# A change to a kernel

A Trainium2 kernel in raw Bass. Each change is traced through the code before it is run; then its result is given, and at the end why.

## The inputs

From the reference program:

~~~python
D_MODEL = 1024
BATCH = 1
SEQ = 512
DEPTH = 1
DEC_BATCH = 8
DEC_SEQ = 8
PAST_LEN = 1024
PAGE_SIZE = 128
SSM_WIDTH = D_MODEL // 2
SSM_GROUP = 16
SSM_GROUPS = SSM_WIDTH // SSM_GROUP
SSM_STATE = 64
N_HEADS = 8
N_KV_HEADS = 2
Q_PER_KV = N_HEADS // N_KV_HEADS
HEAD_DIM = 64
ATTN_WIDTH = N_HEADS * HEAD_DIM
KV_WIDTH = N_KV_HEADS * HEAD_DIM
WINDOW = 128
ROPE_DIM = HEAD_DIM // 4
ROPE_THETA = 500000.0
SPLITS = [SSM_WIDTH, SSM_WIDTH + ATTN_WIDTH, SSM_WIDTH + ATTN_WIDTH + KV_WIDTH,
          SSM_WIDTH + ATTN_WIDTH + 2 * KV_WIDTH, SSM_WIDTH + ATTN_WIDTH + 2 * KV_WIDTH + D_MODEL]
IN_WIDTH = SSM_WIDTH + ATTN_WIDTH + 2 * KV_WIDTH + 2 * D_MODEL
PEER_HEADS = 8
PEER_KEYS = 128
PEER_EXPERTS = PEER_KEYS * PEER_KEYS
PEER_KEY_DIM = 128
PEER_HALF = PEER_KEY_DIM // 2
PEER_TOPK = 16
PEER_BLOCK = 128
ALPHA = (2.0 * DEPTH) ** 0.25
BETA = (8.0 * DEPTH) ** -0.25
LN_EPS = 1e-5
NEG_INF = -1e30
kernel_name = "hybrid_s5_swa_peer_deepnorm_step"
~~~

The reference program's inputs, by name, type and shape:

~~~text
x_prompt: float32 [1, 512, 1024]
x_sample: float32 [8, 8, 1024]
cache_k_win: float32 [1, 8, 128, 2, 64]
cache_v_win: float32 [1, 8, 128, 2, 64]
state_ssm_re: float32 [1, 8, 32, 64]
state_ssm_im: float32 [1, 8, 32, 64]
w_in: float32 [1, 1024, 3328]
b_in: float32 [1, 3328]
ssm_a_re: float32 [1, 32, 64]
ssm_a_im: float32 [1, 32, 64]
ssm_log_dt: float32 [1, 32]
ssm_b_re: float32 [1, 32, 64, 16]
ssm_b_im: float32 [1, 32, 64, 16]
ssm_c_re: float32 [1, 32, 16, 64]
ssm_c_im: float32 [1, 32, 16, 64]
ssm_d: float32 [1, 512]
w_glu: float32 [1, 512, 2048]
b_glu: float32 [1, 2048]
attn_sinks: float32 [1, 8]
w_attn_up: float32 [1, 512, 1024]
w_out: float32 [1, 1024, 1024]
ln1_g: float32 [1, 1024]
ln1_b: float32 [1, 1024]
peer_wq: float32 [1, 1024, 1024]
peer_k1: float32 [1, 8, 128, 64]
peer_k2: float32 [1, 8, 128, 64]
peer_u: float32 [1, 16384, 1024]
peer_v: float32 [1, 16384, 1024]
ln2_g: float32 [1, 1024]
ln2_b: float32 [1, 1024]
~~~

## The kernel

This version passes the check below. Parts that the changes do not touch are left out, as marked.

~~~python
import math
from contextlib import ExitStack
import numpy as np
import concourse.bass as bass
from concourse import mybir
F32, U32 = mybir.dt.float32, mybir.dt.uint32
ALU, ACT = mybir.AluOpType, mybir.ActivationFunctionType
AX = mybir.AxisListType.X
DM, SEQ, NSEQ, STEP, PAST = 1024, 512, 8, 8, 1024
SSM, G, GC, NS = 512, 32, 16, 64
NH, NKV, HD, WIN, ROPE = 8, 2, 64, 128, 16
HP = NH // NKV
NE, KEYS, TOPK, HALF = 16384, 128, 16, 64
# ... lines 14 to 20 left out
COLS = [(0, 192), (192, 384)]
FIRST = 24
ORDER = [1, 0, 2, 3, 4]
PIECES = 8
GATHER, DENSE = [1, 0, 2], [3, 4]
SELECT = [1, 3, 4, 0, 2]
DT, D0 = 128 * len(DENSE), 320
CHUNKS = NE // 128
SLOT_BASE = {1: 0, 0: 128, 2: 192}
NQ = 128 + 64 + 128
STEP_SLOTS = 4
ACT_LAG, GATE_LAG, DIAG_LAG, ADD_LAG = 5, 6, 7, 8
V_LAG = 4
DIAGS = 8
# ... lines 35 to 41 stand in the diff
          ("h0", 2 * GP * NSEQ), ("dskip", G * GC), ("masks", 2 * (WIN + 64)), ("rope", 5 * ROPE), ("bgs", 8), ("bga", 8), ("bglu", 16),
          ("sinkp", NH), ("sinks", NKV), ("iota", TOPK), ("bqkv", 768)]
SM, _c = {}, 0
for _n, _w in _SMALL:
    SM[_n] = (_c, _c + _w)
    _c += _w
SMC = _c
def n_slots(t):
    return 64 if t == 0 else 128
def tile_of(q):
# ... lines 52 to 57 stand in the diff
         ("s", 0, 1), ("gates", 0, 4), ("gates", 0, 5), ("pv", 0, 1), ("gates", 0, 6), ("gates", 0, 7), ("y", 0), ("y", 1), ("ht",)]
    s += [("merge", 0, m) for m in range(8)]
    s += [("wo", 1), ("wo", 0), ("xt", 1), ("xt", 0)] + [("wq", 0, h) for h in range(4)] + [("sc", 1, 0)]
    s += [("wq", 0, h) for h in range(4, 8)]
    s += [("top", 1, h) for h in range(4)] + [("sc", 1, 1), ("choose", 1, 0)]
    def selection(t):
        return [[("sc", t, 0), ("sc", t, 1), ("top", t, 0)] if t > 2 else [("sc", t, 0), ("top", t, 0)]] + \
            [[("top", t, h)] for h in (1, 2, 3)] + [[("choose", t, 0)]] + \
            [([] if t > 2 or h > 4 else [("sc", t, 1)]) + [("top", t, h)] for h in range(4, 8)] + \
            [[("choose", t, 1)] + ([("gt", t)] if t in DENSE else [("fold",)] if t == 0 else [])]
    first = [[("top", 1, h)] for h in range(4, 8)] + [[("choose", 1, 1)]]
# ... lines 69 to 82 stand in the diff
            entry += hots[:take]
# ... lines 84 to 89 stand in the diff
        while q < pre and q * total <= at * pre:
            s.append(("slot", q))
# ... lines 92 to 110 stand in the diff
        s.append(("v", c))
        if q == end and ("final", 2) not in s:
            s.append(("final", 2))
    assert q == end and not late
    return s + [("final", t) for t in DENSE]
def item_jobs(item):
    k, a, ad = item[0], item[1:], "AD"
# ... lines 118 to 169 left out
class Plan:
    def __init__(self):
        self.items = schedule()
        self.filled, self.drained, self.before, self.bank = {}, {}, {}, {}
# ... lines 174 to 176 left out
        last, n, counts, turn, hot_turn, kinds = {}, 0, {"D": 0, "A": 0, "S": 0, "V": 0}, 0, 0, {}
        for at, item in enumerate(self.items):
            kinds[item[0]] = kinds.get(item[0], 0) + 1
            self.index[item] = kinds[item[0]]
            for key, who, pieces in item_jobs(item):
                if key[0] == "po":
                    bank = 6 + key[2]
                elif key[0] in ("tr", "h"):
                    bank = 5 if key[0] == "tr" else 4
                elif key[0] == "va":
                    bank = 2 * DENSE.index(key[1]) + key[2]
                elif key[0] == "v":
                    bank = None
# ... lines 190 to 196 stand in the diff
                    bank, turn = turn % 4, turn + 1
                n += key[0] != "va"
                self.filled[key], self.bank[key] = n, bank
                if who:
                    counts[who] += 1
                    self.drained[key] = who, counts[who]
                    self.before[key] = last.get(bank)
                    last[bank] = self.drained[key]
# ... lines 205 to 213 left out
def hybrid_step(nc, io):
# ... lines 215 to 217 left out
    for i, p in enumerate(pieces):
        slot = i % PIECES if i < len(plan.pieces) else TABLE_SLOTS[(i - len(plan.pieces)) % len(TABLE_SLOTS)]
# ... lines 220 to 224 left out
    with ctx:
        def sb(name, shape, dt=F32):
            return ctx.enter_context(nc.sbuf_tensor(name, shape, dt))
        def sem(name):
            return ctx.enter_context(nc.semaphore(name))
# ... lines 230 to 241 left out
        def s(name, *dims):
            a, b = SM[name]
            v = small[:, a:b]
            if len(dims) == 2:
                v = v.rearrange("p (a b) -> p a b", a=dims[0])
            if len(dims) == 3:
                v = v.rearrange("p (a b c) -> p a b c", a=dims[0], b=dims[1])
            return v
        def view(at, *dims):
            v = R[:, at:at + math.prod(dims)]
            if len(dims) == 2:
                v = v.rearrange("p (a b) -> p a b", a=dims[0])
            if len(dims) == 3:
                v = v.rearrange("p (a b c) -> p a b c", a=dims[0], b=dims[1])
            if len(dims) == 4:
                v = v.rearrange("p (a b c d) -> p a b c d", a=dims[0], b=dims[1], c=dims[2])
            return v
# ... lines 259 to 276 left out
        oTg = [view(4352, 4, 192), view(26240, 4, 384)]
        kT, rt = view(31008, TOK), view(31584, 4, 10, 8)
        Pg, Psm = [view(2304, 4, 2 * WIN), view(27776, 4, 2 * WIN)], view(2304, 4, WIN + 64)
        PTg = [view(3328, 2, 4, 128), view(28800, 2, 4, 128)]
# ... lines 281 to 286 stand in the diff
        q2B = [view(31488, 384)] + [wring[:, 2 * ((h - 1) // 2), 384 * ((h - 1) % 2):384 * ((h - 1) % 2) + 384] for h in range(1, NH)]
        def q2T(t, h):
            if t > 1:
# ... lines 290 to 292 left out
        x1 = [view(a, DM) for a in (0, 1024, 15104, 16128, 17152)]
        ring_u = [view(5888 + 1024 * i, DM) for i in range(U_RING)]
# ... lines 295 to 302 left out
        A = [hgT[:, 2 + i, 192:192 + DT] for i in range(2)]
        gates = [view(23296 + GROUP * DT * i, DT // BLOCK, GROUP, BLOCK) for i in range(2)]
# ... lines 305 to 310 left out
        top = view(2816, NH, TOPK)
        posf, ef = view(2944, 2, NH * TOPK), view(3200, 2, NH * TOPK)
        gts, gtf = view(3456, 2, 128), view(3712, 64)
        hdot, hact, aact = view(3776, 2, 128), view(4032, 2, 128), view(4288, 2, 128)
# ... lines 315 to 318 left out
        bank = [ctx.enter_context(nc.psum_tensor(f"bank{i}", [128, 512], F32)) for i in range(8)]
        filled = sem("bank_filled")
        drained = {"D": sem("bank_drained_by_vector"), "A": sem("bank_drained_by_scalar"), "S": sem("scores_read_by_vector"),
                   "V": sem("dense_sums_read_by_vector")}
# ... lines 323 to 347 left out
        g_u = [sem(f"u_rows_in{i}") for i in range(len(ring_u))]
        g_v = [sem(f"v_rows_in{i}") for i in range(len(ring_v))]
        dots, v_used, v_used_d = sem("u_dot_done"), sem("v_rows_used"), sem("v_rows_used_by_vector")
        act_s, a_s, diag_s = sem("gelu_ready"), sem("activation_ready"), sem("diagonal_ready")
        y_s, y_out = sem("y_tile_ready"), sem("y_stored")
        kv_out, ssm_out, win_out = sem("kv_stored"), sem("ssm_stored"), sem("cached_window_stored")
        block = ctx.enter_context(nc.Block())
        def wait_item(eng, item):
            f, d, a, sc = plan.passed[item]
            eng.wait_ge(filled, f)
            eng.wait_ge(drained["D"], d)
            eng.wait_ge(drained["A"], a)
            if sc:
                eng.wait_ge(drained["S"], sc)
        def group(t):
            return int(t > 1)
        def set_of(t):
            return GATHER.index(t) % 2
# ... lines 366 to 369 left out
        on_dve = [weighed_by_vector(q) for q in range(NQ)]
        by_dve = [sum(on_dve[:q + 1]) for q in range(NQ)]
        by_pe = [q + 1 - by_dve[q] for q in range(NQ)]
        def wait_v_used(eng, q):
            eng.wait_ge(v_used_d if on_dve[q] else v_used, by_dve[q] if on_dve[q] else by_pe[q])
        def load_gates(eng, g):
            eng.dma_start(gates[g % 2].rearrange("p b c t -> p b (c t)"),
                          gates_out[:, :, GROUP * g:GROUP * g + GROUP, :].rearrange("b p c t -> p b (c t)")).then_inc(g_in[g % 2], 16)
        @block.sync
        def _(sp):
            xv = io["xT"].rearrange("(k p) n -> p k n", p=128)
            sp.dma_start(xT[:, :, 0:192], xv[:, :, 0:192]).then_inc(xT_in, 16)
            for i, p in enumerate(pieces):
                if i == 1:
                    sp.dma_start(xT[:, :, 192:TOK], xv[:, :, 192:TOK]).then_inc(xT2_in, 16)
# ... lines 385 to 391 stand in the diff
                        sp.dma_start(x1[t][0:tn, :], io["x"][t0:t0 + tn, :]).then_inc(x2_in, 16)
                if p[0] in ("du", "dv"):
                    c = p[1]
                    sp.dma_start(wring[:, slot_of[p], :], io["pu" if p[0] == "du" else "pv"][128 * c:128 * c + 128, :]).then_inc(w_here[slot_of[p]], 16)
                else:
                    sp.dma_start(wring[:, slot_of[p], :], io["w"][i]).then_inc(w_here[slot_of[p]], 16)
                if i == len(plan.pieces) + len(TABLE_SLOTS) - 1:
                    for k in range(2):
                        sp.wait_ge(g_out[k], 16 * (DT // BLOCK // 2))
                    load_gates(sp, 0)
                    load_gates(sp, 1)
                if p[0] == "du" and p[1] >= 2 * GROUP - 3 and (p[1] + 3) % GROUP == 0 and p[1] + 3 < CHUNKS:
                    g = (p[1] + 3) // GROUP
                    sp.wait_ge(dense_s, GROUP * (g - 1))
                    load_gates(sp, g)
        @block.gpsimd
        def _(pool):
# ... lines 409 to 420 left out
            wait_item(pool, ("ws",))
# ... lines 422 to 442 left out
            nc.gpsimd.tensor_tensor(st1, st1, st2, ALU.add).then_inc(pstep, 1)
            pool.wait_ge(pstep, steps + 4)
            nc.gpsimd.tensor_tensor(fin[:, :, :, 1:1 + NSEQ], st1, Wst[:, :, :, 0:NSEQ], ALU.add).then_inc(later_states, 1)
            pool.wait_ge(later_states, 2)
            pool.dma_start(io["ssm"], fin[:, :, :, :].rearrange("p a b c -> p (a b c)")).then_inc(ssm_out, 16)
            for t in GROUPS[0]:
                t0, tn = TILES[t]
                pool.dma_start(x1[t][0:tn, :], io["x"][t0:t0 + tn, :]).then_inc(x_in, 16)
            wait_item(pool, ("merge", 0, 7))
            pool.dma_start(ln1, io["lnp"].rearrange("p (a b) -> p a b", a=4)[:, 0:2, :]).then_inc(ln_in, 16)
            wait_item(pool, ("ht",))
# ... lines 454 to 456 left out
            def u_row(q):
                k, ind = place(q)
                if q == 128:
                    pool.wait_ge(fold_in, 16 * 5)
                elif k == 0 or k == 64:
                    pool.wait_ge(idx_s, 2 * SELECT.index(tile_of(q)) + (2 if k else 1))
                if q >= U_RING:
                    pool.wait_ge(dots, q - U_RING + 1)
                pool.indirect_dma_start(ring_u[q % U_RING], None, io["pu"],
                                        bass.IndirectOffsetOnAxis(ind[:, k:k + 1], 0)).then_inc(g_u[q % U_RING], 16)
            def v_row(q):
                k, ind = place(q)
                if q >= V_RING:
# ... lines 470 to 483 stand in the diff
            def enter(key):
                if plan.before[key]:
                    who, n = plan.before[key]
                    pe.wait_ge(drained[who], n)
                return bank[plan.bank[key]]
            def after(key):
                who, n = plan.drained[key]
# ... lines 491 to 494 left out
            mm, tr = nc.tensor.matmul, nc.tensor.transpose
# ... lines 496 to 669 left out
            def do_wo(t):
# ... lines 671 to 678 left out
            def do_xt(t):
                tn = TILES[t][1]
                pe.wait_ge(x1_s, plan.index[("wo", t)])
# ... lines 682 to 687 left out
            def do_wq(g, h):
# ... lines 689 to 695 left out
            def do_sc(t, i):
                g, tn = group(t), TILES[t][1]
                after(("wq", g, 4 * i + 2))
                after(("wq", g, 4 * i + 3))
                k12 = s("k12", NH, KEYS)
                for side in range(2):
                    rows = slice(64 * side, 64 * side + 64)
                    b = enter(("sc", t, side, i))
                    for h in range(4):
# ... lines 705 to 713 stand in the diff
                d = by_pe[j] - 1
                pe.wait_ge(diag_s, d + 1)
                pe.wait_ge(g_v[j % V_RING], 16 * (j // V_RING + 1))
                for hf in range(2):
# ... lines 718 to 723 stand in the diff
                    mm(bank[6 + hf][:, :], ident, acc[:, 512 * hf:512 * hf + 512], start=False, stop=True).then_inc(filled, 1)
            def do_gt(t):
                pe.wait_ge(idx_s, 2 * SELECT.index(t) + 2)
                b = enter(("gt", t))
                for i, of in enumerate((ef[:, 0, :], ef[:, 1, :], gd)):
                    last = tr(b[:, 128 * i:128 * i + 128], of, ident)
                last.then_inc(filled, 1)
            def do_g(t, i):
                n = DENSE.index(t) * (128 // HOTS) + i
# ... lines 733 to 738 left out
            def do_tr(c, hf):
# ... lines 740 to 745 left out
            def do_h(c):
# ... lines 747 to 751 left out
            def do_v(c):
                w = arrived("dv", c)
                pe.wait_ge(dense_s, c + 1)
                for j, t in enumerate(DENSE):
                    for hf in range(2):
                        b = enter(("va", t, hf)) if c == 0 else bank[2 * j + hf]
                        last = mm(b[:, :], A[c % 2][:, 128 * j:128 * j + 128], w[:, 512 * hf:512 * hf + 512], start=c == 0, stop=c == CHUNKS - 1)
                last.then_inc(filled, 1)
            def do_fold_sum():
                pe.wait_ge(v_used_d, by_dve[191])
                for hf in range(2):
                    b = enter(("po", 0, hf))
# ... lines 764 to 771 stand in the diff
        @block.vector
        def _(dve):
            V = nc.vector
            steps = [0]
# ... lines 776 to 779 left out
            def drain(key, ins):
                who, n = plan.drained[key]
                ins.then_inc(drained[who], 1)
                dve.wait_ge(drained[who], n)
            def full(key):
                dve.wait_ge(filled, plan.filled[key])
# ... lines 786 to 881 left out
                        drain(("ws", ri, i), V.tensor_copy(Wst[:, ri, 4 * i:4 * i + 4, :].rearrange("p g n -> p (g n)"), b[:, 0:4 * CH]))
            def do_rec():
                dve.wait_ge(drained["A"], plan.drained[("ws", 1, 2)][1])
                for c in range(NSEQ, FIRST):
# ... lines 886 to 888 left out
                    ins = V.tensor_tensor(H[:, :, :, c + 1], ta, tb, ALU.add)
# ... lines 890 to 901 left out
                drain(("kv", t), V.tensor_tensor(z[0:tn, 512:768], b[0:tn, 0:256], s("bqkv")[0:tn, 512:768], ALU.add))
# ... lines 903 to 934 left out
            def do_pvs():
                b = full(("so",))
                for kv in range(2):
# ... lines 938 to 940 left out
                    step(ins) if kv == 0 else drain(("so",), ins)
            def do_s(j, kv):
                n, P = plan.index[("s", j, kv)], Pg[group(j + 1)]
                for hf in range(2):
                    b = full(("s", j, kv, hf))
                    if hf == 0:
                        prev = plan.items[:plan.items.index(("s", j, kv))]
                        dve.wait_ge(filled, max(plan.filled[k] for k in (("spn",), *[("pt", *i[1:], 1) for i in prev if i[0] == "pv"])))
                    o = P[:, 2 * hf:2 * hf + 2, :]
                    if j == 0:
                        step(V.memset(o[:, :, 0:128], NEG))
                        drain(("s", j, kv, hf), V.scalar_tensor_tensor(
                            out=o[:, :, 128:256], in0=b[:, :].rearrange("p (a n) -> p a n", a=2)[:, :, 128:256], scalar=HD ** -0.5,
                            in1=maskp[:, 128:256].unsqueeze(1).broadcast_to([128, 2, 128]), op0=ALU.mult, op1=ALU.add))
                    else:
                        drain(("s", j, kv, hf), V.scalar_tensor_tensor(
                            out=o, in0=b[:, :].rearrange("p (a n) -> p a n", a=2), scalar=HD ** -0.5,
                            in1=maskp.unsqueeze(1).broadcast_to([128, 2, 256]), op0=ALU.mult, op1=ALU.add))
                softmax(1 + n, P, s("sinkp")[:, 4 * kv:4 * kv + 4], 4, 2 * WIN)
            def do_pv(j, kv):
# ... lines 961 to 963 left out
                drain(("o", j, kv), V.tensor_copy(oTg[group(t)][rows, :, c:c + 128], b[rows, :].rearrange("p (h n) -> p h n", h=4)))
            def do_merge(g, m):
                cn = COLS[g][1]
                if g and m == 0:
# ... lines 968 to 974 stand in the diff
                                                           op0=ALU.add, op1=ALU.mult))
                step(V.tensor_tensor(q[:, 0], q[:, 0], s_gate, ALU.mult))
                b = full(("up", g, m))
                step(V.tensor_tensor(q[:, 1], b[:, 0:cn], a_gate, ALU.mult))
                drain(("up", g, m), V.tensor_tensor(mTg[g][:, m, :], q[:, 0], q[:, 1], ALU.add))
            norms = [0]
            def layer_norm(out, r, tn, ln):
# ... lines 982 to 986 left out
                V.tensor_scalar(stat[0:tn, 78:79], mv[:, 1:2], EPS, None, ALU.add).then_inc(var_s, 1)
# ... lines 988 to 992 left out
            def do_wo(t):
# ... lines 994 to 996 left out
                for hf in range(2):
                    b = full(("wo", t, hf))
                    half = slice(512 * hf, 512 * hf + 512)
                    drain(("wo", t, hf), V.scalar_tensor_tensor(out=x1[t][0:tn, half], in0=x1[t][0:tn, half], scalar=ALPHA,
                                                                in1=b[0:tn, :], op0=ALU.mult, op1=ALU.add))
                layer_norm(x1[t][0:tn, :], x1[t][0:tn, :], tn, ln1).then_inc(x1_s, 1)
                dve.wait_ge(x1_s, plan.index[("wo", t)])
            def do_wq(g, h):
                if g and h % 2:
                    b = full(("wq", g, h))
                    drain(("wq", g, h), V.tensor_copy(q2B[h], b[:, 0:COLS[g][1]]))
            def top_keys(t, h):
                tn = TILES[t][1]
                for side in range(2):
                    b = full(("sc", t, side, h // 4))
                    sc = b[0:tn, 128 * (h % 4):128 * (h % 4) + 128]
# ... lines 1013 to 1030 left out
            def do_choose(t, part):
# ... lines 1032 to 1039 left out
                gt = gates_of(t)[0:tn, half].rearrange("p (h k) -> p h k", h=NH // 2)
# ... lines 1041 to 1061 left out
                V.tensor_tensor(gt, gt, rs.unsqueeze(2).broadcast_to([tn, NH // 2, TOPK]), ALU.mult).then_inc(idx_s, 1)
# ... lines 1063 to 1065 left out
            def gated(c):
                t = tile_of(STEP_SLOTS * c)
                n, k = set_of(t), STEP_SLOTS * c - SLOT_BASE[t]
                gt = gtf if t == 0 else gts[:, n, :]
                dve.wait_ge(act_s, c + 1)
                k = slice(k, k + STEP_SLOTS)
                V.tensor_tensor(aact[:, n, k], hact[:, n, k], gt[:, k], ALU.mult).then_inc(a_s, 1)
            def add_row(q):
                t = tile_of(q)
                n, k = set_of(t), q - SLOT_BASE[t]
                dve.wait_ge(a_s, q // STEP_SLOTS + 1)
                dve.wait_ge(g_v[q % V_RING], 16 * (q // V_RING + 1))
                if by_dve[q] > 1:
                    dve.wait_ge(v_used_d, by_dve[q] - 1)
                if q == SLOT_BASE[t] or by_dve[q] == 1:
                    if t == 0:
                        dve.wait_ge(filled, plan.filled[("po", 1, 1)])
                    if t == 2:
                        dve.wait_ge(filled, plan.filled[("po", 0, 1)])
                    V.tensor_scalar(acc, ring_v[q % V_RING], aact[:, n, k:k + 1], None, ALU.mult).then_inc(v_used_d, 1)
# ... lines 1086 to 1104 stand in the diff
                if n >= 2:
                    dve.wait_ge(filled, plan.filled[("g", DENSE[(n - 2) * HOTS // 128], (n - 2) % (128 // HOTS))])
                high, gate = turned[t % 2][:, 0, :], turned[t % 2][:, 2, :]
# ... lines 1108 to 1110 left out
            def do_h(c):
# ... lines 1112 to 1117 left out
                V.tensor_tensor(of(A[c % 2]), of(hg[c % 2]), gates[g % 2][:, :, c % GROUP, :], ALU.mult).then_inc(dense_s, 1)
            def do_final(t):
                tn = TILES[t][1]
                dve.wait_ge(ln2_in, 16)
                if t == 2:
                    dve.wait_ge(v_used_d, by_dve[NQ - 1])
                    step(V.scalar_tensor_tensor(out=x1[t], in0=x1[t], scalar=ALPHA, in1=acc, op0=ALU.mult, op1=ALU.add))
                else:
                    for hf in range(2):
                        half = slice(512 * hf, 512 * hf + 512)
                        key = ("va", t, hf) if t in DENSE else ("po", t, hf)
                        dve.wait_ge(filled, plan.filled[("v", CHUNKS - 1) if t in DENSE else key])
                        drain(key, V.scalar_tensor_tensor(out=x1[t][0:tn, half], in0=x1[t][0:tn, half], scalar=ALPHA,
                                                          in1=bank[plan.bank[key]][0:tn, :], op0=ALU.mult, op1=ALU.add))
# ... lines 1132 to 1138 stand in the diff
        @block.scalar
        def _(act):
            S = nc.scalar
            steps = [0]
# ... lines 1143 to 1146 left out
            def drain(key, ins):
                who, n = plan.drained[key]
                ins.then_inc(drained["A"], 1)
                act.wait_ge(drained["A"], n)
            def full(key):
                act.wait_ge(filled, plan.filled[key])
# ... lines 1153 to 1161 left out
            def do_u():
                for c, (c0, cn) in enumerate(COLS):
                    for m in range(4):
                        b = full(("u", c, m))
                        drain(("u", c, m), S.activation(uT[:, m, c0:c0 + cn], b[:, 0:cn], ACT.Identity, bias=s("bu")[:, m:m + 1]))
            def do_ut():
                act.wait_ge(small_in, 16)
                for i in range(8):
                    b = full(("ut", i))
                    drain(("ut", i), copy(u_tok[0:CH, :, i, :], b[0:CH, :].rearrange("p (g c) -> p g c", c=GC)))
# ... lines 1172 to 1205 left out
            def do_turn(t):
                t0, tn = TILES[t]
                b = full(("qt", t))
                if t == 0:
                    drain(("qt", t), copy(qs.rearrange("p b (h q) -> p h b q", h=HP),
                                          b[:, :].rearrange("p (h n) -> p h n", h=4)[:, :, 0:tn].rearrange("p h (b q) -> p h b q", q=STEP)))
                else:
                    c = 0 if t == 1 else rel(t)
                    drain(("qt", t), copy(qTg[group(t)][:, :, c:c + 128], b[:, :].rearrange("p (h n) -> p h n", h=4)))
                b = full(("kt", t))
                drain(("kt", t), copy(kT[:, t0:t0 + tn], b[:, 0:tn]))
                if t == 4:
                    act.wait_ge(roped, plan.index[("qkv", t)])
                    act.dma_start(io["kwp"], zt[4][:, 512:640]).then_inc(kv_out, 16)
                    act.dma_start(io["vwp"], zt[4][:, 640:768]).then_inc(kv_out, 16)
                if t == 0:
                    act.wait_ge(roped, plan.index[("qkv", t)])
                    for o, c in (("kws", 512), ("vws", 640)):
                        act.dma_start(io[o][:, WIN - STEP:WIN, :], zt[0][0:64, c:c + 128]).then_inc(kv_out, 16)
            def exponentials(n, scores, width):
                act.wait_ge(scored, n)
                step(S.activation(stat[:, 8:8 + width], stat[:, 8:8 + width], ACT.Exp))
                S.activation(scores, scores, ACT.Exp).then_inc(expd_s, 1)
            def do_ss():
                exponentials(1, Psm, 4)
            def do_pvs():
                PT = PTg[0]
                b = full(("spc",))
                drain(("spc",), copy(PT[:, 0].rearrange("p a b -> p (a b)"), b[:, :]))
                b = full(("spn",))
                drain(("spn",), copy(PT[0:64, 1].rearrange("p a b -> p (a b)"), b[0:64, :]))
            def do_s(j, kv):
                exponentials(1 + plan.index[("s", j, kv)], Pg[group(j + 1)], 4)
            def do_pv(j, kv):
                n, PT = plan.items.index(("pv", j, kv)), PTg[group(j + 1)]
                act.wait_ge(filled, max(plan.filled[k] for k in (("so",), *[("o", *i[1:]) for i in plan.items[:n] if i[0] == "pv"])))
                for i in range(2):
                    b = full(("pt", j, kv, i))
# ... lines 1244 to 1262 stand in the diff
                                                 bias=s("bglu")[:, 8 + m:9 + m]))
            norms = [0]
            def deviation(tn):
                norms[0] += 1
                act.wait_ge(var_s, norms[0])
                S.activation(stat[0:tn, 79:80], stat[0:tn, 78:79], ACT.Sqrt).then_inc(std_s, 1)
            def do_wo(t):
                deviation(TILES[t][1])
            def do_xt(t):
                t0, tn = TILES[t]
                for hf in range(2):
                    b = full(("xt", t, hf))
                    drain(("xt", t, hf), copy(xT[:, 4 * hf:4 * hf + 4, t0:t0 + tn], b[:, :].rearrange("p (k n) -> p k n", k=4)[:, :, 0:tn]))
            def do_wq(g, h):
                if h % 2 == 0 or g == 0:
                    if h == 0:
                        wait_item(act, ("wo", GROUPS[g][-1]))
# ... lines 1280 to 1282 left out
                    drain(("wq", g, h), copy(q2B[h] if g else q2T(1, h), b[:, 0:COLS[g][1]] if g else b[:, 64:192]))
            def do_choose(t, part):
# ... lines 1285 to 1287 left out
                S.activation(gates_of(t)[0:tn, half], gates_of(t)[0:tn, half], ACT.Exp).then_inc(sce_s, 1)
            def do_fold():
                n = set_of(0)
                act.wait_ge(idx_s, 2 * SELECT.index(0) + 2)
                act.dma_start(idxf[0:64, :], idx[0:64, n % 2, 0:64]).then_inc(fold_in, 16)
                act.dma_start(idxf[64:128, :], idx[0:64, n % 2, 64:128]).then_inc(fold_in, 16)
# ... lines 1294 to 1313 stand in the diff
                    wait_item(act, ("wq", 0, 7))
                if t - 2 in DENSE:
                    act.wait_ge(filled, plan.filled[("g", t - 2, 128 // HOTS - 1)])
                drain(("gt", t), copy(turned[t % 2], b[:, 0:384].rearrange("p (a n) -> p a n", a=3)))
            def low_hots(t, i):
                n = DENSE.index(t) * (128 // HOTS) + i
                if n >= 2:
                    act.wait_ge(filled, plan.filled[("g", DENSE[(n - 2) * HOTS // 128], (n - 2) % (128 // HOTS))])
# ... lines 1322 to 1325 left out
                S.activation(low_hot[n % 2], low_hot[n % 2], ACT.Relu, bias=1.0, scale=-1.0).then_inc(low_s, 1)
            def do_g(t, i):
# ... lines 1328 to 1336 left out
                drain(("g", t, i), copy(stage[blk % 2].rearrange("p c t -> p t c")[:, part:part + HOTS, :], b[:, :].rearrange("p (t c) -> p t c", t=HOTS)))
                if part + HOTS == BLOCK:
                    act.dma_start(gates_out[blk], stage[blk % 2]).then_inc(g_out[blk % 2], 16)
            def do_tr(c, hf):
                b = full(("tr", c, hf))
                drain(("tr", c, hf), copy(UT[c % 2][:, 4 * hf:4 * hf + 4, :], b[:, :].rearrange("p (k n) -> p k n", k=4)))
            def do_h(c):
# ... lines 1344 to 1346 left out
                drain(("h", c), S.activation(hg[c % 2], b[:, 0:DT], ACT.Gelu))
            def do_final(t):
                t0, tn = TILES[t]
                deviation(tn)
                act.wait_ge(y_s, [1, 0, 2, *DENSE].index(t) + 1)
# ... lines 1352 to 1358 stand in the diff
                    here[item[0]](*item[1:])
            act.wait_ge(y_out, 16 * 5)
            act.wait_ge(kv_out, 16 * 4)
            act.wait_ge(ssm_out, 16)
            act.wait_ge(win_out, 16 * 2)
def packed_inputs(I):
# ... lines 1365 to 1368 left out
    wu, wq, wkv, wgs, wga = np.split(w_in, [512, 1024, 1280, 2304], axis=1)
    bu, bq, bkv, bgs, bga = np.split(b_in, [512, 1024, 1280, 2304])
    wq = wq.reshape(DM, NH, HD)[:, order].reshape(DM, 512)
    bq = bq.reshape(NH, HD)[order].reshape(512)
    kmaj = lambda w: w.reshape(-1, 128, w.shape[1]).transpose(1, 0, 2)
    wu, wq, wkv, wgs, wga = (kmaj(w) for w in (wu, wq, wkv, wgs, wga))
    glu, up = kmaj(f("w_glu")), kmaj(f("w_attn_up").reshape(NH, HD, DM)[order].reshape(512, DM))
    wo, wpq = kmaj(f("w_out")), kmaj(f("peer_wq"))
# ... lines 1377 to 1408 left out
    parts = {
# ... lines 1410 to 1446 left out
~~~

## The check

Each version is built for the chip and then run in the instruction-level simulator with its race detector on. The run must end, and the outputs must be finite and agree with the reference within bounds. A version can fail by a data race, a semaphore race, a deadlock, NaN or inf, wrong values, a read of memory that it has not written, or a refusal by the build. The simulator fills memory that was never written with NaN and refuses most reads of bytes that still belong to an earlier tile. The race detector takes semaphore waits and drains, with what follows from them, as order. Queue order serves between TensorE's matmuls and transposes, except in the row-tile case below; on another engine it does not order a compute instruction's write after an earlier compute instruction's read, whatever the distance. It also counts as data races, when nothing orders them, two engines on one PSUM bank and 32-partition quadrant, reads included; two matmuls from different row tiles of one tiling mode into one bank and quadrant; and two Pool instructions in which different Q7 cores both read or both write the same 16 partitions, the cores being counted from each operand's start partition. A wait on an engine's compute instruction covers its earlier compute instructions. Most reads of SBUF or PSUM bytes last written under another tensor's name are refused, padding included.

## Change 1, to the kernel above

~~~diff
--- before.py
+++ after.py
@@ -35,7 +35,8 @@
 HOTS, BLOCK, GROUP = 4, 32, 8
 U_RING, V_RING = 4, 5
 TABLE_SLOTS = [1, 3, 5, 7]
-SPAN = {"qkv": 11, "turn": 2, "s": 8, "pv": 3, "gates": 10, "merge": 8, "wo": 14, "xt": 1, "wq": 5, "sc": 1, "top": 5, "choose": 9,
+AHEAD = 4
+SPAN = {"qkv": 11, "turn": 2, "s": 9, "pv": 4, "gates": 10, "merge": 8, "wo": 14, "xt": 1, "wq": 5, "sc": 1, "top": 5, "choose": 9,
         "gt": 1, "g": 2, "fold": 1}
 _SMALL = [("bu", 4), ("ident", 128), ("fold", 64), ("are", GP), ("aim", GP), ("ldt", GP), ("bb", 2 * GP * GC),
           ("cc", 2 * GP * GC), ("k12", NH * KEYS), ("maskp", 2 * WIN),
@@ -52,6 +53,8 @@
     return 1 if q < 128 else 0 if q < 192 else 2
 def weighed_by_vector(q):
     return q >= 96 + 32 or (q < 96 and q % 2 == 1)
+def due(what, q):
+    return 0 <= q < NQ and (what == "slot" or (q < 128) == (what == "lag"))
 def schedule():
     s = [("tables",), ("u",), ("ut",), ("uc",), ("qkv", 0), ("qkv", 1), ("turn", 0), ("turn", 1), ("wt",), ("k",), ("ws",),
          ("rec",), ("ss",), ("gates", 0, 0), ("gates", 0, 1), ("pvs",), ("s", 0, 0), ("gates", 0, 2), ("gates", 0, 3), ("pv", 0, 0),
@@ -69,14 +72,15 @@
     mix = [[("qkv", 2)], [("qkv", 3)], [("qkv", 4)], [("turn", 2), ("turn", 3), ("turn", 4), ("s", 1, 0)]]
     parts = [(j, kv) for j in range(1, 4) for kv in range(2)]
     for n, (j, kv) in enumerate(parts):
-        mix.append([("pv", j, kv)] + ([("s", *parts[n + 1])] if n + 1 < len(parts) else []))
+        mix.append([("pv", j, kv)] + ([("s", *parts[n + 1])] if n + 1 < len(parts) else []) + ([("gates", 1, n)] if n < AHEAD else []))
     for m in range(8):
-        mix += [[("gates", 1, m)], [("merge", 1, m)]]
+        mix += [[("gates", 1, m)]] if m >= AHEAD else []
+        mix += [[("merge", 1, m)]]
     mix += [[("wo", 2)], [("wo", 3), ("xt", 2)], [("wo", 4), ("xt", 3)], [("xt", 4), ("wq", 1, 0)]]
     mix += [[("wq", 1, h)] for h in range(1, 8)]
     mix = [(first.pop(0) if first else []) + entry for entry in mix]
     hots = []
-    for t in [*DENSE, 0]:
+    for t in DENSE:
         some = selection(t)
         for n, entry in enumerate(some):
             take = -(-len(hots) // (len(some) - n))
@@ -84,6 +88,7 @@
             hots = hots[take:]
         mix += some
         hots = [("g", t, i) for i in range(128 // HOTS)] if t in DENSE else []
+    mix += [hots[i:i + 2] for i in range(0, len(hots), 2)]
     pre, q, at = 128, 0, 0
     total = sum(SPAN[item[0]] for entry in mix for item in entry)
     for entry in mix:
@@ -92,19 +97,17 @@
             q += 1
         s += entry
         at += sum(SPAN[item[0]] for item in entry)
-    s += [("slot", n) for n in range(q, pre)]
+    s += [("slot", n) for n in range(q, pre)] + [("lag", n) for n in range(pre, pre + ADD_LAG)] + [("close",), ("final", 1)]
     s += [("tr", 0, 0), ("tr", 0, 1), ("tr", 1, 0), ("h", 0), ("tr", 1, 1)]
-    q, end, late = pre, NQ + ADD_LAG, selection(2)
+    q, end, late = pre, NQ + ADD_LAG, selection(0) + selection(2)
     for c in range(CHUNKS):
         s += [("tr", c + 2, 0)] if c + 2 < CHUNKS else []
         s += [("h", c + 1)] if c + 1 < CHUNKS else []
-        if c % 2 == 0 and c >= 12 and late:
+        if late:
             s += late.pop(0)
-        while q < end and (q - pre) * (CHUNKS - 6) <= c * (end - pre):
-            s.append(("slot", q))
+        while q < end and (q - pre) * (CHUNKS - 6 - 12) <= (c - 12) * (end - pre):
+            s.append(("slot" if q >= pre + ADD_LAG else "dot", q))
             q += 1
-            if q == 128 + ADD_LAG:
-                s += [("close",), ("final", 1)]
             if q == 192 + ADD_LAG:
                 s += [("fold_sum",), ("final", 0)]
         s += [("tr", c + 2, 1)] if c + 2 < CHUNKS else []
@@ -190,7 +193,7 @@
                 elif key[0] in ("gt", "g"):
                     bank, hot_turn = hot_turn % 2, hot_turn + 1
                 elif key[0] == "sc":
-                    bank = key[2] + {1: 4, 0: 2, 2: 6}.get(key[1], 4 - 2 * key[3])
+                    bank = key[2] + {1: 4, 0: 6, 2: 6}.get(key[1], 4 - 2 * key[3])
                 elif at < scores:
                     bank, turn = turn % 8, turn + 1
                 else:
@@ -281,6 +284,7 @@
         kc, vc = view(23296, NSEQ, WIN), view(23296 + 1024, NSEQ, WIN)
         sg = view(11008, 2, 8, 192)
         gateg = [view(2304, 2, 1, 192), view(23936, 2, 3, 384)]
+        sgB = view(15104, AHEAD, 2, 384)
         partg = [view(2688, 2, 192), view(30848, 2, 384)]
         mTg = [view(23296, KT, 192), view(27776, KT, 384)]
         q2P0 = view(23296, NH, WIN)
@@ -385,7 +389,7 @@
                 if before_in_slot[p]:
                     sp.wait_ge(filled, plan.filled[plan.last_use[before_in_slot[p]]])
                 if p == (1, "wo", 0):
-                    wait_item(sp, ("ht",))
+                    wait_item(sp, ("merge", 1, AHEAD - 1))
                     sp.dma_start(ln2, io["lnp"].rearrange("p (a b) -> p a b", a=4)[:, 2:4, :]).then_inc(ln2_in, 16)
                     for t in GROUPS[1]:
                         t0, tn = TILES[t]
@@ -470,14 +474,15 @@
                     wait_v_used(pool, q - V_RING)
                 pool.indirect_dma_start(ring_v[q % V_RING], None, io["pv"],
                                         bass.IndirectOffsetOnAxis(ind[:, k:k + 1], 0)).then_inc(g_v[q % V_RING], 16)
-            for q in range(U_RING):
-                u_row(q)
             for item in plan.items:
-                if item[0] == "slot":
-                    q = item[1]
-                    if q + U_RING < NQ:
+                if item[0] in ("slot", "lag", "dot"):
+                    what, q = item
+                    if q in (0, 128):
+                        for n in range(U_RING if what != "lag" else 0):
+                            u_row(q + n)
+                    if q + U_RING < NQ and what != "lag" and not q < 128 <= q + U_RING:
                         u_row(q + U_RING)
-                    if 0 <= q - V_LAG < NQ:
+                    if due(what, q - V_LAG):
                         v_row(q - V_LAG)
         @block.tensor
         def _(pe):
@@ -705,9 +710,9 @@
                         last = mm(b[0:tn, 128 * h:128 * h + 128], q2T(t, 4 * i + h)[rows], k12[rows, 4 * i + h, :],
                                   start=True, stop=True)
                     last.then_inc(filled, 1)
-            def do_slot(q):
+            def weigh(what, q):
                 j = q - ADD_LAG
-                if not 0 <= j < NQ or on_dve[j]:
+                if not due(what, j) or on_dve[j]:
                     return
                 if j == 0:
                     enter(("po", 1, 0)), enter(("po", 1, 1))
@@ -718,6 +723,10 @@
                     last = mm(bank[6 + hf][:, :], diag[:, d % DIAGS, :], ring_v[j % V_RING][:, 512 * hf:512 * hf + 512],
                               start=d == 0, stop=False)
                 last.then_inc(v_used, 1)
+            def do_slot(q):
+                weigh("slot", q)
+            def do_lag(q):
+                weigh("lag", q)
             def do_close():
                 pe.wait_ge(v_used_d, by_dve[127])
                 for hf in range(2):
@@ -764,8 +773,8 @@
                     mm(b[0:64, :], s("fold"), acc[:, 512 * hf:512 * hf + 512], start=True, stop=True).then_inc(filled, 1)
             here = {"u": do_u, "ut": do_ut, "uc": do_uc, "wt": do_wt, "k": do_k, "ws": do_ws, "y": do_y, "ht": do_ht, "qkv": do_qkv,
                     "turn": do_turn, "ss": do_ss, "pvs": do_pvs, "s": do_s, "pv": do_pv, "gates": do_gates, "merge": do_merge,
-                    "wo": do_wo, "xt": do_xt, "wq": do_wq, "sc": do_sc, "slot": do_slot, "gt": do_gt, "g": do_g, "tr": do_tr, "h": do_h,
-                    "v": do_v, "close": do_close, "fold_sum": do_fold_sum}
+                    "wo": do_wo, "xt": do_xt, "wq": do_wq, "sc": do_sc, "slot": do_slot, "lag": do_lag, "gt": do_gt, "g": do_g, "tr": do_tr,
+                    "h": do_h, "v": do_v, "close": do_close, "fold_sum": do_fold_sum}
             for item in plan.items:
                 if item[0] in here:
                     here[item[0]](*item[1:])
@@ -968,7 +977,7 @@
                     wait_item(dve, ("pv", 3, 1))
                     dve.wait_ge(kv_out, 64)
                 gt, q = gateg[g][:, m % 2, :, :], partg[g]
-                s_gate, a_gate = (gt[:, 0], gt[:, 1]) if g else (sg[:, 0, m], sg[:, 1, m])
+                s_gate, a_gate = (sgB[:, m, 0], sgB[:, m, 1]) if g and m < AHEAD else (gt[:, 0], gt[:, 1]) if g else (sg[:, 0, m], sg[:, 1, m])
                 b = full(("gl", g, m))
                 dve.wait_ge(drained["A"], plan.drained[("gb", g, m)][1])
                 drain(("gl", g, m), V.scalar_tensor_tensor(out=q[:, 0], in0=b[:, 0:cn], scalar=s("bglu")[:, m:m + 1], in1=gt[:, 2 if g else 0],
@@ -1086,19 +1095,28 @@
                 else:
                     V.scalar_tensor_tensor(out=acc, in0=ring_v[q % V_RING], scalar=aact[:, n, k:k + 1], in1=acc,
                                            op0=ALU.mult, op1=ALU.add).then_inc(v_used_d, 1)
-            def do_slot(q):
-                if q % STEP_SLOTS == GATE_LAG % STEP_SLOTS and 0 <= q - GATE_LAG < NQ:
-                    gated((q - GATE_LAG) // STEP_SLOTS)
+            def dot(q):
+                t = tile_of(q)
+                n, k = set_of(t), q - SLOT_BASE[t]
                 if q == 128:
                     dve.wait_ge(fold_in, 16 * 5)
+                dve.wait_ge(g_u[q % U_RING], 16 * (q // U_RING + 1))
+                V.tensor_tensor_reduce(out=ring_u[q % U_RING], in0=ring_u[q % U_RING], in1=x1[t], scale=1.0, scalar=0.0,
+                                       op0=ALU.mult, op1=ALU.add, accum_out=hdot[:, n, k:k + 1]).then_inc(dots, 1)
+            def finish(what, q):
+                if q % STEP_SLOTS == GATE_LAG % STEP_SLOTS and due(what, q - GATE_LAG):
+                    gated((q - GATE_LAG) // STEP_SLOTS)
+                if due(what, q - ADD_LAG) and on_dve[q - ADD_LAG]:
+                    add_row(q - ADD_LAG)
+            def do_lag(q):
+                finish("lag", q)
+            def do_dot(q):
+                dot(q)
+                finish("dot", q)
+            def do_slot(q):
                 if q < NQ:
-                    t = tile_of(q)
-                    n, k = set_of(t), q - SLOT_BASE[t]
-                    dve.wait_ge(g_u[q % U_RING], 16 * (q // U_RING + 1))
-                    V.tensor_tensor_reduce(out=ring_u[q % U_RING], in0=ring_u[q % U_RING], in1=x1[t], scale=1.0, scalar=0.0,
-                                           op0=ALU.mult, op1=ALU.add, accum_out=hdot[:, n, k:k + 1]).then_inc(dots, 1)
-                if 0 <= q - ADD_LAG < NQ and on_dve[q - ADD_LAG]:
-                    add_row(q - ADD_LAG)
+                    dot(q)
+                finish("slot", q)
             def do_g(t, i):
                 n = DENSE.index(t) * (128 // HOTS) + i
                 dve.wait_ge(drained["A"], plan.drained[("gt", t)][1])
@@ -1132,7 +1150,7 @@
                 layer_norm(x1[t][0:tn, :], x1[t][0:tn, :], tn, ln2).then_inc(y_s, 1)
             here = {"tables": do_tables, "wt": do_wt, "k": do_k, "ws": do_ws, "rec": do_rec, "qkv": do_qkv, "ss": do_ss, "pvs": do_pvs,
                     "s": do_s, "pv": do_pv, "merge": do_merge, "wo": do_wo, "wq": do_wq, "top": do_top, "choose": do_choose,
-                    "slot": do_slot, "g": do_g, "h": do_h, "final": do_final}
+                    "slot": do_slot, "lag": do_lag, "dot": do_dot, "g": do_g, "h": do_h, "final": do_final}
             for item in plan.items:
                 if item[0] in here:
                     here[item[0]](*item[1:])
@@ -1244,19 +1262,22 @@
                     drain(("pt", j, kv, i), copy(PT[:, i].rearrange("p a b -> p (a b)"), b[:, :]))
             def do_gates(g, m):
                 if m == 0:
-                    wait_item(act, ("pv", 3, 1) if g else ("ws",))
-                    if g:
-                        act.wait_ge(kv_out, 64)
-                if g and m >= 2:
+                    wait_item(act, ("ht",) if g else ("ws",))
+                if g and m == AHEAD:
+                    wait_item(act, ("pv", 3, 1))
+                    act.wait_ge(kv_out, 64)
+                if g and m >= AHEAD + 2:
                     act.wait_ge(drained["D"], plan.drained[("up", g, m - 2)][1])
                 for i, what in enumerate(("gs", "ga")):
                     b = full((what, g, m))
-                    drain((what, g, m), S.activation(gateg[1][:, m % 2, i] if g else sg[:, i, m], b[:, 0:COLS[g][1]], ACT.Sigmoid,
-                                                     bias=s("b" + what)[:, m:m + 1]))
+                    to = sg[:, i, m] if g == 0 else sgB[:, m, i] if m < AHEAD else gateg[1][:, m % 2, i]
+                    drain((what, g, m), S.activation(to, b[:, 0:COLS[g][1]], ACT.Sigmoid, bias=s("b" + what)[:, m:m + 1]))
             def do_merge(g, m):
-                if g == 0 and m == 0:
-                    wait_item(act, ("pv", 0, 1))
-                if g == 0 and m >= 2:
+                if m == 0:
+                    wait_item(act, ("pv", 3, 1) if g else ("pv", 0, 1))
+                    if g:
+                        act.wait_ge(kv_out, 64)
+                if m >= 2:
                     act.wait_ge(drained["D"], plan.drained[("up", g, m - 2)][1])
                 b = full(("gb", g, m))
                 drain(("gb", g, m), S.activation(gateg[g][:, m % 2, 2 if g else 0], b[:, 0:COLS[g][1]], ACT.Sigmoid,
@@ -1294,20 +1315,26 @@
                 act.dma_start(gtf[0:64, :], gts[0:64, n % 2, 0:64]).then_inc(fold_in, 16)
                 act.dma_start(gtf[64:128, :], gts[0:64, n % 2, 64:128]).then_inc(fold_in, 16)
                 act.dma_start(x1[0][64:128, :], x1[0][0:64, :]).then_inc(fold_in, 16)
-            def do_slot(q):
+            def slot_work(what, q):
                 j = q - ACT_LAG
-                if j % STEP_SLOTS == 0 and 0 <= j < NQ:
+                if j % STEP_SLOTS == 0 and due(what, j):
                     t = tile_of(j)
                     n, k = set_of(t), slice(j - SLOT_BASE[t], j - SLOT_BASE[t] + STEP_SLOTS)
                     act.wait_ge(dots, j + STEP_SLOTS)
                     S.activation(hact[:, n, k], hdot[:, n, k], ACT.Gelu).then_inc(act_s, 1)
                 j = q - DIAG_LAG
-                if 0 <= j < NQ and not on_dve[j]:
+                if due(what, j) and not on_dve[j]:
                     d = by_pe[j] - 1
                     act.wait_ge(a_s, j // STEP_SLOTS + 1)
                     if d >= DIAGS:
                         act.wait_ge(v_used, d - DIAGS + 1)
                     S.activation(diag[:, d % DIAGS, :], ident, ACT.Copy, scale=aact[:, set_of(tile_of(j)), j:j + 1]).then_inc(diag_s, 1)
+            def do_slot(q):
+                slot_work("slot", q)
+            def do_lag(q):
+                slot_work("lag", q)
+            def do_dot(q):
+                slot_work("dot", q)
             def do_gt(t):
                 b = full(("gt", t))
                 if t == DENSE[0]:
@@ -1352,7 +1379,8 @@
                 act.dma_start(io["y"][t0:t0 + tn, :], x1[t][0:tn, :]).then_inc(y_out, 16)
             here = {"tables": do_tables, "u": do_u, "ut": do_ut, "uc": do_uc, "wt": do_wt, "k": do_k, "ws": do_ws, "y": do_y, "ht": do_ht,
                     "turn": do_turn, "ss": do_ss, "pvs": do_pvs, "s": do_s, "pv": do_pv, "gates": do_gates, "merge": do_merge,
-                    "wo": do_wo, "xt": do_xt, "wq": do_wq, "choose": do_choose, "fold": do_fold, "slot": do_slot, "gt": do_gt, "g": do_g,
+                    "wo": do_wo, "xt": do_xt, "wq": do_wq, "choose": do_choose, "fold": do_fold, "slot": do_slot, "lag": do_lag, "dot": do_dot,
+                    "gt": do_gt, "g": do_g,
                     "tr": do_tr, "h": do_h, "final": do_final}
             for item in plan.items:
                 if item[0] in here:
~~~

### Trace

1. The hunks, in order.
 - `AHEAD = 4`; SPAN for s and pv.
 - `due(what, q)`.
 - Schedule: gates(1,0..3) move beside the pv items; selection(0) leaves the mix; remaining hots go two per entry.
 - After slot 127: eight `lag` items, close and final 1, then `dot` items 128 to 135; late = selection(0)+selection(2), one entry per chunk.
 - sc bank for t=0 goes from 2/3 to 6/7.
 - `sgB = view(15104, 4, 2, 384)`, 3072 columns, 15104..18176.
 - sync: x1 loads wait for ("merge",1,3).
 - Pool: u_row priming at q=0 and q=128.
 - PE, DVE and ACT: slot work split by `due`.
 - DVE merge gate source; ACT gates and merge waits.

2. Pool row counts. At slot q < 128 with U_RING=4, u_row(q+4) runs unless q < 128 <= q+4, so slots 124..127 skip it. Slot 0 primes rows 0..3 and then row 4. In slot 0, u_row(4) waits dots >= 1, which is dot 0; DVE does dot 0 in its slot 0 from row 0. Lag 128 satisfies `q in (0,128)` but range(0) adds nothing. Dot 128 primes rows 128..131, then row 132. u_row(128) waits fold_in >= 80 and dots >= 125. Row 132 waits dots >= 129, which is dot(128) on DVE; g_u[0] reaches 16*33 from row 128. Each row is gathered once.

3. v rows. In slots, v_row(q-4) runs for q-4 in 0..123; lag 128..131 gives 124..127. Dot 132..135 gives due("dot", 128..131), and slot 136 on gives 132 on. For "slot", due returns true for any 0<=q<NQ; at q=136, q-4=132, q-5=131, q-6=130, q-7=129 and q-8=128, so nothing repeats. For "dot" 128, q-4=124 gives (124<128)=True against False, hence not due. Rows close exactly once.

4. ACT and DVE pieces. GELU: j=q-5 on multiples of 4. Slot 125 does j=120 and lag 129 does 124, waiting dots 128: met. Dot 133 does j=128, waiting dots >= 132; dot 131 comes before it on DVE. gated: GATE_LAG 6, lag 130 covers 124 and dot 134 covers 128. Does act_s order hold? Lag 130 waits act_s 32 and c=32 waits 33: ordered. add_row: lag 128..135 covers rows 120..127, on PE for q >= 96. PE weighs rows 96..127 through lag, with by_pe at row 127 equal to 128-48 = 80. Diags: lag 128..134 covers 121..127. Then close waits v_used_d >= 48. Nothing is dropped.

5. Does `add_row(128)` overwrite acc safely? At q == SLOT_BASE[0] and t == 0 it waits filled for ("po",1,1), the last close matmul. Slot 136 comes after close. The line closes it.

6. Priority of selection(0), which reuses data. Its order: late entries at one per chunk from c=0. selection(0) has 4+1+4+1 = 10 entries, c=0..9: [sc(0,0),top0], top1..3, choose(0,0), [sc(0,1),top4], top5..7, [choose(0,1),fold]. Dots need (q-128)*(110) <= (c-12)*(end-128); first at c=12. So the fold precedes dot 128, on ACT at c=9 and in Pool's wait of 80. SELECT = [1,3,4,0,2] matches the new order 1,3,4,0,2, so idx_s >= 2*3+2 = 8 is met by choose(0,1) before the fold.

7. Banks for sc(0): 6+i by key[2]. key is (sc,t,side,i), so key[2] is side and banks 6 and 7 serve both i. These banks held po(1) until final 1, which drains it before; plan.before comes from `last` in item order. Is ("po",1) registered at the close item? item_jobs for close is left out; but `enter(("po",1,0))` in do_slot needs `before`. The earlier occupant of banks 6 and 7 then must be whoever precedes the item that registers po 1. With sc(0) after final(1), `last[6]` is po(1)'s drain. sc(2) already used 6+side while po(1) and po(0) lived around it: formerly c >= 12, interleaved with po(0). Now selection(2) runs at c=10..19, finishing long before fold_sum at q=200, (72*110)/220... end=328, so c-12 >= (199-128)*110/200 = 39, c about 51. po(0) therefore enters after sc(2) is read. Drain order follows.

8. Were banks 2/3 for sc(0) the reason for moving? va banks: 2*DENSE.index(t)+hf gives 0..3, filled from v(0) on. sc(0) at c=0 would collide with va; 6/7 avoids that. tr uses 5, h uses 4. Banks stand clear.

9. Hots of tile 4. After selection(4), hots hold 32 g items placed two per entry: banks 0/1 by turn. These finish in the mix before slot 128, before va at v(0); enter(va) waits `before`. SPAN holds "g". The gates store waits in sync are unchanged and come after the du pieces by order.

10. Which piece order does sync follow? `load_gates(sp,0)` waits g_out, then g, from ACT after all g. The first four stream pieces, du 0, du 1, du 2 and dv 0, come first; tr(0) is after slots 0..127. No cycle: g items do not need du pieces. The dense loads for c > 1 wait on last_use in item order.

11. idx/gts sets: set_of(t) = GATHER.index(t)%2, so 1->0, 0->1, 2->0. choose(2) now runs at c=10..19, around dots from c=12. Set 0 belonged to tile 1, whose rows ended at lag 135 before c=0. hdot, hact and aact set 0 are reused at q>=192. gts and idx set 0 of tile 1: u rows 0..127 and v rows 0..127 are gathered by the Pool. choose(2) writes idx[:,0] on DVE; v_row(127) was read before g_v was awaited and consumed before close, and final(1) on DVE waits filled of po(1). Completion covers the index read. Tile 0's idx set 1 is folded to idxf by ACT's DMA; does tile 4 or any dense tile write those? Dense uses gd/ef; do_choose's interior is left out, but the order among dense tiles and 0 is unchanged.

12. Region R: sgB 15104..18176. x1[2..4] are at 15104, 16128, 17152..18176. Exactly the same bytes, hence the sync wait for merge(1,3) before loading x1[2..4]. wait_item includes drains of that item and earlier, so up(1,3) covers the DVE reads of sgB. But who owned 15104..18176 before? ACT gates(1,0) now waits ("ht",) as sync formerly did before loading x1 there, so the area is free from then.

13. Does that sync wait deadlock? Sync is in-order: p == (1,"wo",0) is issued only after merge(1,3) ends. The pieces before it must cover merge(1,3): merges precede wo in use order, if pieces are listed by first use. Later pieces are needed only from wo(2) onward, and x1[2..4] are first read by wo(2). The wait holds back only loads whose consumers lie beyond merge(1,3).

14. gateg[1] slots. gates(1,4) waits pv(3,1) and kv_out 64 as the old m == 0 did; m=4 and 5 write slots 0 and 1 for the first time, and m=6 waits up(1,4). Gate plane 2, written by merge(1,0), now carries its own pv(3,1) and kv_out waits, and merge(1,m>=2) waits up(1,m-2). DVE reads sgB after `drained["A"]` of gb(1,m), a later ACT instruction. That is an instruction completion, which covers the gates' writes.

15. Tile 0's queries, read by sc(0) at c=0 and c=5: are their bytes overwritten by the dense loads, for example gates at 23296..27392 or UT? q2P0 spans 23296..24320, but gateg[1] (23936..26240) was already written before sc(0) in the old order, so tile 0 cannot depend on all of it. The lines of q2T for t <= 1, hgT and UT are left out, so the printed code does not settle this. The scratch of top and choose already ran beside the dense loop for tile 2.

16. Operand legality: sgB[:, m, i] is [128, 384] SBUF fp32 as an ACT output and a DVE input. The Vector instruction takes one PSUM input (bank) and SBUF seconds, all from partition 0, which the Trainium skill's Vector page allows. `sgB[:, m, 0]` matches cn = 384.

17. Semaphore order on y_s: final 1, 0, 2, 3, 4 matches `[1, 0, 2, *DENSE]`. `late` has 20 entries, emptied by c=19, so the assert holds. q reaches 328 when c-12 >= 199*110/200 = 109.45, c=122 < 128.

18. Forecast: no printed line shows a fault. The riskiest new access is sgB over the x1 bytes, closed by `wait_item(sp, ("merge", 1, AHEAD - 1))`; the open item is where tile 0's queries live once the dense loop has begun. A pass is the likelier result, with a data race or stale data there as the alternative.

Verdict before the run: it passes the check (chance of passing: 70 in 100).

### Result

The version passed the check. It also gave the right result on a Trainium2 chip.

## Why change 1 passed

A near version deadlocked:

~~~text
DeadlockException: Deadlock detected!
simulate(): machine quiescent with 6 timeline(s) still parked — deadlock:
  Core 0: PE waits for DVE, DVE waits for PE.
  Core 0: PE is stuck at I-5067 (EventSemaphore, just before kernel.py:722): scores_read_by_vector (Sem103) is 4 and must be >= 19. DVE I-12226 (MatchReplace, kernel.py:1022) would add 1, but comes 494 instructions after I-11437, where DVE is stuck; 15 more instructions would add to it.
[cut]
~~~

From that version to this one (the hunks that bear on the fault; 11 others are left out):

~~~diff
--- before.py
+++ after.py
@@ -96,5 +98,5 @@
         s += entry
         at += sum(SPAN[item[0]] for item in entry)
-    s += [("slot", n) for n in range(q, pre)]
+    s += [("slot", n) for n in range(q, pre)] + [("lag", n) for n in range(pre, pre + ADD_LAG)] + [("close",), ("final", 1)]
     s += [("tr", 0, 0), ("tr", 0, 1), ("tr", 1, 0), ("h", 0), ("tr", 1, 1)]
     q, end, late = pre, NQ + ADD_LAG, selection(0) + selection(2)
@@ -105,8 +107,6 @@
             s += late.pop(0)
         while q < end and (q - pre) * (CHUNKS - 6 - 12) <= (c - 12) * (end - pre):
-            s.append(("slot", q))
+            s.append(("slot" if q >= pre + ADD_LAG else "dot", q))
             q += 1
-            if q == 128 + ADD_LAG:
-                s += [("close",), ("final", 1)]
             if q == 192 + ADD_LAG:
                 s += [("fold_sum",), ("final", 0)]
~~~

The risk was the wait PE takes when it opens banks 6 and 7. `enter(("po", 1, 0))` runs in slot 8 (`j == 0`), but its wait is `plan.before`, the last drain recorded for that bank in item order. The item registering po(1) is left out; the count below indicates `close`.

In the near version `close` followed slot 135, at chunk 16 (7*110 <= 200*(c-12)). `late` had issued sc(0) at chunks 0 and 5 and sc(2) at 10 and 15, all in banks 6 and 7. Four S drains per tile in order 1, 3, 4, 0, 2 make sc(2), side 0, second half number 19. That is exactly "is 4 and must be >= 19". PE in slot 8 therefore waited for DVE to read scores PE had yet to produce; DVE waited on PE, likely for data held behind that slot.

Here `[("lag", n) ...] + [("close",), ("final", 1)]` precedes the chunk loop. po(1) is recorded before sc(0) and sc(2): sc(0)'s first half instead waits for po(1)'s drain, and each later score group waits for the one before it in the bank. The earlier passing kernel was protected because `close` fell at chunk 5, sc(2) began at chunk 12, and sc(0) used banks 2 and 3.

The rule comes from the code, confirmed by the message: a wait must not name a drain that depends on work the waiting engine issues after that wait.

The trace in hindsight. Step 7 decided it: it placed sc(0) after final(1), named item order as the source of `before`, and quoted the early enter. It did not say that this early enter deadlocks if `close` comes later, and step 18 ranked sgB as the riskiest access instead.

Step 7 is false in "interleaved with po(0)": formerly sc(2)'s entries ran at chunks 12 to 30 and fold_sum at 44. Its "c about 51" is 52, since 71*110/200 is 39.05. Step 4's "PE weighs rows 96..127 through lag" is too wide: with `ADD_LAG` 8, slots 104 to 127 weigh rows 96 to 119, and the lag items weigh only rows 120 to 127.

Steps 7, 9, 12, 13 and 15 rest on left-out lines: the po registration, piece order, `plan.passed`, and where tile 0's queries lie. The pass settles the checker's side of step 15's doubt; the chip also gave the right result.

To carry over. When a change moves work across the item that registers a bank's owner, compare that item's position with the slot where the engine actually enters the bank, and check that no drain recorded between them becomes the awaited one.
